# A change to a kernel

A Trainium2 kernel in raw Bass. Each change is traced through the code before it is run; then its result is given, and at the end why.

## The inputs

From the reference program:

~~~python
D_MODEL = 1024
BATCH = 1
SEQ = 256
DEPTH = 2
HEAD_DIM = 64
N_SB_HEADS = 12
SB_WIDTH = N_SB_HEADS * HEAD_DIM
N_MEM_HEADS = 4
MEM_WIDTH = N_MEM_HEADS * HEAD_DIM
MEM_TOKENS = 256
MIX_WIDTH = SB_WIDTH + MEM_WIDTH
POOL_WINDOWS = (2, 4, 8, 16)
N_POOL_GROUPS = len(POOL_WINDOWS)
POOL_WIDTH = SB_WIDTH
POOL_GROUP = POOL_WIDTH // N_POOL_GROUPS
D_FF = -(-8 * D_MODEL // (3 * 256)) * 256
SB_BLOCK = 128
N_A_LAYERS = DEPTH // 2
N_B_LAYERS = DEPTH - N_A_LAYERS
EPS = 1e-6
DEPTH_2 = 1
PLE_DIM = 256
RMS_EPS = 1e-6
A_HEAD_DIM = 64
A_HEADS = D_MODEL // 128
A_WIDTH = A_HEADS * A_HEAD_DIM
MOBA_BLOCK = 256
MOBA_TOPK = 3
Q_CHUNK = 16
REL_BUCKETS = 32
REL_MAX_EXACT = REL_BUCKETS // 2
REL_MAX_DIST = 128
B_HEAD_DIM = 64
B_HEADS = D_MODEL // 128
B_WIDTH = B_HEADS * B_HEAD_DIM
DECAY_RANK = 64
ICLR_RANK = 64
GN_EPS = 64e-5
A_COLS = 4 * A_WIDTH
RW_COLS = 4 * B_WIDTH + DECAY_RANK + ICLR_RANK
IN_COLS = A_COLS + RW_COLS + 2 * D_MODEL
_drawn_inputs = setup_inputs
def setup_inputs(seed=0):
    out = dict(first_inputs(seed))
    for name, value in second_inputs(seed + 1).items():
        if name != "x":
            out[name + "_2"] = value
    return out
def setup_inputs(seed=0):
    import zlib
    import numpy as np
    out = dict(_drawn_inputs(seed))
    spreads = {}
    factors = {'mem_norm': 8.0,
     'b_norm_mix': 6.059,
     'k_k_2': 13.474,
     'ln_x_b_2': 4.283,
     'kv_norm': 3.185,
     'b_norm_ffn': 4.811}
    for name, (base, spread) in spreads.items():
        noise = np.random.default_rng([zlib.crc32(name.encode()), seed]).standard_normal(out[name].shape)
        drawn = base * np.exp(spread * noise) if base else spread * noise
        out[name] = __import__('jax').numpy.asarray(drawn.astype(out[name].dtype))
    for name, factor in factors.items():
        out[name] = (out[name] * factor).astype(out[name].dtype)
    return out
~~~

## The kernel

This version passes the check below. Parts that the changes do not touch are left out, as marked.

~~~python
from contextlib import ExitStack
import numpy as np
import concourse.bass as bass
from concourse import mybir
from concourse.alu_op_type import AluOpType as ALU
ACT = mybir.ActivationFunctionType
F32 = mybir.dt.float32
F32R = mybir.dt.float32r
AX_X = mybir.AxisListType.X
P = 128
D = 1024
T = 256
KD = D // P
HALF = 64
# ... lines 15 to 20 left out
SCALE = HALF ** -0.5
# ... lines 22 to 40 left out
U_RW = U_DNB + N_DN
# ... lines 42 to 44 left out
U_QA = U_RW + 9
U_KA = U_QA + 2
U_VA = U_KA + 2
U_ZA = U_VA + 2
U_GATE = U_ZA + 2
U_PA = U_GATE + 8
U_PB = U_PA + 2
# ... lines 52 to 55 left out
UNIT = 16 * P
DN_TILES = KF // 2
DN_FIRST = [(0, 0), (1, 0), (0, 1), (1, 1)]
DN_REST = [(m, h) for m in range(2, KD) for h in range(2)]
SLOTS = 4
AHEAD = 2
def first_group(u):
    g = u
# ... lines 64 to 69 stand in the diff
for _name, _n in [("mem_norm", 8), ("a_norm_mix", 8), ("a_norm_ffn", 8), ("kv_norm", 8), ("b_norm_mix", 8),
                  ("b_norm_ffn", 8), ("final_norm", 8), ("g_pre_2", 8), ("g_post_2", 8), ("a_scale", 6),
                  ("mu_shift_2", 17), ("w0_2", 4), ("a0_2", 4), ("k_k_2", 4), ("k_a_2", 4), ("r_k_2", 4),
                  ("ln_x_w_2", 4), ("ln_x_b_2", 4)]:
    VEC[_name] = _at
    _at += _n
# ... lines 76 to 100 left out
def program(nc, io, out):
    ctx = ExitStack()
    with ctx:
        def sem(name):
            return ctx.enter_context(nc.semaphore(name))
        def sb(name, shape, dt=F32, scope=None):
            return (scope or ctx).enter_context(nc.sbuf_tensor(name, shape, dt))
        hi = sb("hi", [P, SLOTS, UNIT], F32R)
# ... lines 109 to 111 left out
        lo = sb("lo", [P, SLOTS, UNIT], F32R)
        X = sb("X", [P, KD, T])
        X2 = sb("X2", [P, 2, KD, T], F32R)
        XH, XL = X2[:, 0, :, :], X2[:, 1, :, :]
# ... lines 116 to 118 left out
        RS = sb("RS", [P, 2, T])
# ... lines 120 to 180 left out
        SGT = sb("SGT", [P, 16, T], F32, block2)
        YAH = sb("YAH", [P, 4, T], F32R, block2)
        YAL = sb("YAL", [P, 4, T], F32R, block2)
        ZA = sb("ZA", [P, 4, T], F32, block2)
# ... lines 185 to 191 left out
        QA = sb("QA", [P, 4, T], F32, early)
        KA = sb("KA", [P, 4, T], F32, early)
# ... lines 194 to 231 left out
        ps += [ctx.enter_context(nc.psum_tensor(f"ps{i}", [P, 512], F32)) for i in range(2, 6)]
        both = ctx.enter_context(nc.psum_tensor("ps67", [P, 2, 512], F32))
        ps += [both[:, 0, :], both[:, 1, :]]
        PROJ, STAT, LOG, TRA, OUTP = ps[0:2], ps[2], ps[3:5], ps[5], ps[6:8]
        DOWN = OUTP
        GATE_UP = (both, front)
        loaded = [sem(f"loaded{i}") for i in range(SLOTS)]
        vecs_in, x_in, mem_in, group_in = sem("vecs_in"), sem("x_in"), sem("mem_in"), sem("group_in")
        hi_ready, lo_ready = sem("hi_ready"), sem("lo_ready")
        unit_done = sem("unit_done")
# ... lines 242 to 247 stand in the diff
        hh_ready, hl_ready = sem("hh_ready"), sem("hl_ready")
        eh_ready, el_ready = sem("eh_ready"), sem("el_ready")
        gate_in, silu_done, h_done = sem("gate_in"), sem("silu_done"), sem("h_done")
        sq_done, stat_done, rv_done, rs_done = sem("sq_done"), sem("stat_done"), sem("rv_done"), sem("rs_done")
        const_done = sem("const_done")
        plain_done = sem("plain_done")
        pool_chain, dve_chain, act_chain = sem("pool_chain"), sem("dve_chain"), sem("act_chain")
# ... lines 255 to 275 left out
        kk_sq, kk_rv, kk_rn, bon_in, exp_done = sem("kk_sq"), sem("kk_rv"), sem("kk_rn"), sem("bon_in"), sem("exp_done")
        hats_done, own_max, own_exp, own_norm = sem("hats_done"), sem("own_max"), sem("own_exp"), sem("own_norm")
        own_y, yah_ready, yal_ready = sem("own_y"), sem("yah_ready"), sem("yal_ready")
        za_in, za_done, z_done, gates_in, gates_done = (sem("za_in"), sem("za_done"), sem("z_done"), sem("gates_in"),
# ... lines 280 to 307 left out
        plan = [("consts",), ("mem_in",), ("split", 1), ("mem_sum",), ("split", 2), ("unit_mk", 0), ("x_in",), ("unit_mv", 1),
                ("split", 3), ("x_square",), ("table",), ("x_sum",), ("pads",), ("unit_mk", U_MEMB), ("split", 4),
                ("unit_qm", U_IN), ("split", 5), ("hi", 6)]
        plan += [("unit_pool", U_IN + 1), ("logits", 0), ("logits", 1), ("lo", 6, 0), ("soft", 0), ("soft", 1), ("lo", 6, 1),
                 ("norm", 0), ("norm", 1), ("hi", 7), ("pool", 0)]
        plan += [("unit_pool", U_IN + 2), ("turn", 0), ("logits", 2), ("lo", 7, 0), ("soft", 2), ("lo", 7, 1), ("norm", 2),
                 ("hi", 8), ("pool", 1)]
        plan += [("unit_pool", U_IN + 3), ("pv", 0), ("turn", 1), ("logits", 3), ("lo", 8, 0), ("soft", 3), ("lo", 8, 1),
                 ("norm", 3), ("hi", 9), ("pool", 2)]
        plan += [("unit_mv", U_MVB), ("pv", 1), ("turn", 2), ("lo", 9, 0), ("grouped", 0), ("lo", 9, 1), ("grouped", 1), ("pv", 2),
# ... lines 318 to 334 left out
            plan += [("sblog", h + 2)] if ahead else []
            plan += [("out_part", 1, 0, 3, 6), ("out_part", 1, 1, 0, 6)] if h == NSB - 1 else []
            plan += [("sbpv", h // 2)] if h % 2 else []
            plan += [("bpv", 6), ("bpv", 7)] if h == 7 else []
        plan += [("out_part", n, m, 6, 7) for n in range(2) for m in range(2)]
        plan += [("out_part", n, m, 7, 8) for n in range(2) for m in range(2)]
# ... lines 341 to 346 stand in the diff
            return a.unsqueeze(1).to_broadcast([P, 2, T])
        def turns():
            return [0] * 8
        def z_bank(h):
            return LOG[0] if h % 2 == 0 else (LOG[1], TRA)[h // 2 % 2]
        def memory_bank(g):
# ... lines 353 to 361 left out
        second = [("rw_first",), ("unit_lr", U_LR), ("shift", 1), ("shift", 4), ("tanh",), ("unit_rw", U_RW + 3), ("keys_in",),
                  ("unit_rw", U_RW + 4), ("shift", 0), ("low",), ("kk",), ("unit_rw", U_RW + 5), ("mix_in",), ("kk_norm",), ("decays",),
                  ("unit_rw", U_RW + 6), ("keys",), ("exps",), ("unit_rw", U_RW + 7), ("shift", 2),
                  ("hats", 0), ("unit_rw", U_RW + 8), ("bonus",), ("hats", 1), ("bonus_out",), ("late", U_RW + 8), ("fill", U_QA, 0), ("fill", U_QA, 1)]
# ... lines 366 to 381 left out
        fills_ = [("fill", u, half, part) for u in range(U_QA + 1, U_PA) for half in range(2) for part in range(2)]
# ... lines 383 to 443 left out
        def _(sp):
# ... lines 445 to 450 left out
            def load(u, s, n):
                if not isinstance(u, int) or u >= SLOTS:
                    sp.wait_ge(unit_done, u - SLOTS + 1)
# ... lines 454 to 486 left out
        def _(pe):
# ... lines 488 to 490 left out
            def bank_free(g):
                if not isinstance(g, int) or g >= 2:
                    pe.wait_ge(evac_done, g - 1)
            def product(dst, wh, wl, xh, xl, first, last):
                nc.tensor.matmul(dst, wh, xh, start=first, stop=False, skip_group_check=True)
                nc.tensor.matmul(dst, wh, xl, start=False, stop=False, skip_group_check=True)
                return nc.tensor.matmul(dst, wl, xh, start=False, stop=last, skip_group_check=True)
            def wide_product(bank, wh, wl, x, first, last):
                nc.tensor.matmul(bank[:, 0:T], wl, x[:, 0, :], start=first, stop=False, skip_group_check=True)
                return nc.tensor.matmul(bank, wh, x, start=False, stop=last, skip_group_check=True)
            def channels(u, s, g, gp, rh, rl, k0=0, ready=None):
# ... lines 502 to 518 left out
                last.then_inc(unit_done, 1)
            def tokens(u, s, g, gp, rh, rl, k0=0, between=None):
# ... lines 521 to 535 left out
                last.then_inc(unit_done, 1)
# ... lines 537 to 613 left out
            def half(u, n):
# ... lines 615 to 633 left out
                if n == 1:
                    last.then_inc(unit_done, 1)
            def out_part(j, m, n0, n1):
# ... lines 637 to 649 left out
                if m == 1 and n1 == 8:
                    last.then_inc(unit_done, 1)
            def gu(u0):
# ... lines 653 to 655 left out
                def unit(u, s):
# ... lines 657 to 665 left out
                    last.then_inc(unit_done, 1)
# ... lines 667 to 669 left out
            def down(u0):
                layer = 0 if u0 == U_DNA else 1
                g0 = first_group(u0)
                def half(u, s, turn, h):
                    if h == 0:
                        if half_i[0] is None:
                            bank_free(g0 + turn)
                        else:
                            pe.wait_ge(evac_done, half_i[0] * 2 + (g0 + turn + 1))
# ... lines 679 to 689 left out
                    last.then_inc(unit_done, 1)
# ... lines 691 to 705 left out
            def logits(g):
                if g % 2:
                    return
                pe.wait_ge(evac_done, first_group(U_IN) + 1)
# ... lines 710 to 738 left out
            def grouped(b):
# ... lines 740 to 754 left out
                bank = (LOG[0], LOG[1], OUTP[0])[b]
# ... lines 756 to 766 left out
            def blogits(g):
                if g == 5:
                    return
                pe.wait_ge(evac_done, first_group(M_UNITS[0]) + 1)
# ... lines 771 to 796 left out
            def sbz(h):
                pe.wait_ge(evac_done, first_group(max(Q_UNITS[h // 4], K_UNITS[h // 4])) + 1)
# ... lines 799 to 817 left out
            def sbcum(h):
                z = z_bank(h)
                for part, ready, s in ((0, sb_upper, SPH[:, h % 2, :]), (1, sb_lower, SPL[:, h % 2, :])):
                    pe.wait_ge(ready, h + 1)
                    nc.tensor.matmul(z[:, 0:3 * P], ntri[:, :], s[:, :], start=False, stop=False, skip_group_check=True)
                    last = nc.tensor.matmul(z[:, 2 * P:3 * P], nones[:, :], s[:, 0:P], start=False, stop=part == 1,
                                            skip_group_check=True)
                last.then_inc(sb_cum, 1)
            def sbpv(pair):
                pe.wait_ge(sb_wt, 2 * pair + 2)
                pe.wait_ge(evac_done, first_group(V_UNITS[pair // 2]) + 1)
                bank = out_bank(f"s{pair}")
                for sj in range(2):
                    for h in (2 * pair, 2 * pair + 1):
                        q = HALF * (h % 2)
                        W, c = WT[:, h % 2, :], slice(h * HALF, (h + 1) * HALF)
                        if sj == 0:
                            nc.tensor.matmul(bank[q:q + HALF, 0:T], V[:, 0, c], W[:, P:3 * P], start=True, stop=False,
                                             skip_group_check=True)
                        else:
                            last = nc.tensor.matmul(bank[q:q + HALF, P:T], V[:, 1, c], W[:, 0:P], start=False, stop=True,
# ... lines 839 to 855 left out
                need(pe, taken[b], fills[b])
            def mm(dst, w, x, first=False, last=True):
                return nc.tensor.matmul(dst, w, x, start=first, stop=last, skip_group_check=True)
            def unit_rw(u):
                simple(XH, XL, 0, lambda u: from_x(32) if u == U_RW else None)(u)
            def fill(u, half, part=None):
# ... lines 862 to 877 stand in the diff
                            bank_free(g)
                        half_ready(u, 1)
                    for k in ks:
                        xh, xl = (r[:, k, half * P:(half + 1) * P] for r in (XH, XL))
                        wh, wl = (w[:, u % 4, k * T:(k + 1) * T] for w in (hi, lo))
                        dst = PROJ[g % 2][:, half * T:(half + 1) * T]
# ... lines 884 to 886 left out
                else:
                    if u == U_PA and half == 0:
# ... lines 889 to 894 left out
                if half == 1 and part != 0:
                    last.then_inc(unit_done, 1)
            def rows(u, g, n0, nk, rh, rl):
                bank_free(g)
                for m in range(2):
                    for k in range(nk):
                        c = slice((n0 + m * nk + k) * P, (n0 + m * nk + k + 1) * P)
                        last = product(PROJ[g % 2][:, m * T:(m + 1) * T], hi[:, u % 4, c], lo[:, u % 4, c],
# ... lines 903 to 908 left out
            def unit_lr(u):
                g = first_group(u)
                bank_free(g)
# ... lines 912 to 917 left out
                last.then_inc(unit_done, 1)
# ... lines 919 to 955 left out
                pe.wait_ge(kk_sq, 1)
                token_sums(TR, TMP, 4)
            def kk_norm():
                pe.wait_ge(rn_done, 1)
                to_channels((LOG0, LOG1))
            def bonus():
# ... lines 962 to 968 stand in the diff
                    for e, b in enumerate(OWN_LOG):
                        q = HALF * e
                        last = mm(ps[b][:, i * T:(i + 1) * T], QA[q:q + HALF, p, i * P:(i + 1) * P], KA[q:q + HALF, p, :], i == 0)
                        if i == 1:
                            last.then_inc(filled[b], 1)
            def mturn(h):
# ... lines 975 to 984 left out
            def mpv(p):
# ... lines 986 to 988 left out
                pe.wait_ge(evac_done, first_group(U_VA + 1) + 1)
# ... lines 990 to 999 left out
            def tok(g, kind):
                if (g, kind) == (0, 2):
                    pe.wait_ge(hats_done, 1)
# ... lines 1003 to 1010 left out
            def grams(g, wave):
                if (g, wave) == (0, 0):
                    pe.wait_ge(hats_done, 1)
# ... lines 1014 to 1195 left out
            def pair_of(u0, groups, ready):
                for k0, k1 in groups:
                    for u in (u0, u0 + 1):
# ... lines 1199 to 1209 left out
                        if k1 == KD:
                            last.then_inc(unit_done, 1)
# ... lines 1212 to 1218 left out
            def eup(j):
# ... lines 1220 to 1223 left out
                rows(U_EUP, first_group(U_EUP) + j, 4 * j, 2, PH, PL).then_inc(part_done if j < 3 else unit_done, 1)
            def unit_pb(u):
# ... lines 1226 to 1234 left out
                last.then_inc(unit_done, 1)
# ... lines 1236 to 1238 left out
            def unit_egate(u):
# ... lines 1240 to 1243 left out
                elif u == U_EGATE + 3:
                    g = first_group(u)
                    bank_free(g)
                    for m in range(2):
# ... lines 1248 to 1252 left out
                        last.then_inc(half_out if m == 0 else unit_done, 1)
# ... lines 1254 to 1272 left out
        def _(act):
            def split_hi(u, s, n):
# ... lines 1275 to 1281 left out
                nc.scalar.activation(hi[:, s, 0:h], raw[:, s, 0:h], ACT.Copy).then_inc(hi_ready, 1)
                if isinstance(u, int) and u == 1:
                    act.wait_ge(loaded[s], 16)
                nc.scalar.activation(hi[:, s, h:n], raw[:, s, h:n], ACT.Copy).then_inc(hi_ready, 1)
# ... lines 1286 to 1306 left out
            def split_tile(dst, src, gain, ready):
                kw = {"scale": gain} if gain is not None else {}
                nc.scalar.activation(dst, src, ACT.Copy, **kw).then_inc(ready, 1)
# ... lines 1310 to 1316 left out
            def mem_in_():
                nc.scalar.preload_act_table_set("sqrt_and_others")
                w = UNIT // 4
                def upper(n, into):
                    c = slice(n * w, (n + 1) * w)
                    nc.scalar.activation(hi[:, 0, c], raw[:, 0, c], ACT.Copy).then_inc(into, 1)
# ... lines 1323 to 1344 left out
            def unit_mv(u):
                g = first_group(u)
                act.wait_ge(rs_done, 1)
                act.wait_ge(unit_done, u + 1)
                act.wait_ge(evac_done, g)
# ... lines 1350 to 1352 left out
                last.then_inc(evac_done, 1)
# ... lines 1354 to 1370 left out
            def gu(u0):
                layer = 0 if u0 == U_GUA else 1
                m0 = N_GU * layer
                def lower_terms(u, s):
                    act.wait_ge(unit_done, u + 1)
                    nc.scalar.activation(GU[:, s % 2, :, :], GATE_UP[(s - u0) % 2][:, :, T:2 * T],
                                         ACT.Copy).then_inc(lower_in, 1)
# ... lines 1378 to 1381 left out
                def hidden(u, s):
# ... lines 1383 to 1389 left out
                    nc.scalar.activation(dst, src, ACT.Copy).then_inc(hh_ready, 1)
# ... lines 1391 to 1397 left out
            def down(u0):
                layer = 0 if u0 == U_DNA else 1
                def half(u, s, n, m):
                    if n:
                        split_hi(u + AHEAD, (s + AHEAD) % 4, n)
                    if m is not None:
# ... lines 1404 to 1409 left out
                        nc.scalar.activation(dst, src, ACT.Copy, scale=gain).then_inc(xh_ready, 1)
# ... lines 1411 to 1422 left out
            def esplit(part):
                c = VEC["b_norm_mix"]
                act.wait_ge(unit_done, U_K)
# ... lines 1426 to 1440 left out
            def turn(g):
                act.wait_ge(att_turned, g + 1)
                need(act, att_pv, g - 1)
                nc.scalar.activation(PTS[:, g % 2, :, :], TRA[:, :].rearrange("p (a b) -> p a b", a=2),
                                     ACT.Copy).then_inc(att_copied, 1)
            def pv(g):
                if g % 2:
                    act.wait_ge(att_pv, g + 1)
                    t = SBT + (g % 4) // 2
                    nc.scalar.activation(HH[:, t, :], OUTP[(g // 2) % 2][:, 0:T], ACT.Copy).then_inc(mh_ready, 1)
            def grouped(b):
                act.wait_ge(grouped_done, b + 1)
                bank = (LOG[0], LOG[1], OUTP[0])[b]
# ... lines 1454 to 1457 left out
            def log_table():
# ... lines 1459 to 1462 left out
                nc.scalar.activation(notbefore[:, :], first_mask[:, :], ACT.Copy).then_inc(sb_consts, 1)
            def half(u, n):
# ... lines 1465 to 1468 left out
                nc.scalar.activation(hi[:, v % 4, n * h:(n + 1) * h], raw[:, v % 4, n * h:(n + 1) * h],
                                     ACT.Copy).then_inc(hi_ready, 1)
# ... lines 1471 to 1480 left out
            def bturn(g):
                act.wait_ge(att_turned, g + 1)
                need(act, att_pv, g - 1)
                nc.scalar.activation(PTS[:, g % 2, :, :], memory_bank(g)[:, :].rearrange("p (a b) -> p a b", a=2),
                                     ACT.Copy).then_inc(att_copied, 1)
            def bpv(g):
                if g % 2:
                    act.wait_ge(att_pv, g + 1)
                    n = PAIRS.index(f"m{(g - 4) // 2}")
                    nc.scalar.activation(HH[:, tile_of(n), :], OUTP[n % 2][:, 0:T], ACT.Copy).then_inc(mh_ready, 1)
# ... lines 1491 to 1503 left out
            def sbpv(pair):
                act.wait_ge(sb_pv, 2 * pair + 2)
                n = PAIRS.index(f"s{pair}")
                nc.scalar.activation(HH[:, tile_of(n), :], OUTP[n % 2][:, 0:T], ACT.Copy).then_inc(mh_ready, 1)
# ... lines 1508 to 1514 left out
            def split_half(u, half):
                if u < N_UNITS:
                    h = UNIT // 2
                    if half == 0:
                        act.wait_ge(loaded[u % 4], 16 * (u // 4 + 1))
                    nc.scalar.activation(hi[:, u % 4, half * h:(half + 1) * h], raw[:, u % 4, half * h:(half + 1) * h],
# ... lines 1521 to 1527 stand in the diff
                    j = u - U_ZA
                    act.wait_ge(za_in, j + 1)
                    z = ZA[:, 2 * j:2 * j + 2, :]
                    nc.scalar.activation(z, z, ACT.Silu).then_inc(za_done, 1)
            def gate_sig(j0, j1):
                act.wait_ge(gates_in, j1)
                for j in range(j0, j1):
                    z = SGT[:, 2 * j:2 * j + 2, :]
# ... lines 1536 to 1541 left out
            def shift(part):
                if part != 3:
                    shift_in(part)
            def shift_in(part):
                a, b = (4 * part, 4 * part + 4) if part < 4 else (16, 17)
                act.wait_ge(evac_done, first_group(SHIFTS[part]) + 1)
# ... lines 1548 to 1550 left out
                for t in range(a, b):
                    c = VEC["mu_shift_2"] + t
                    last = nc.scalar.activation(shifted_to(part, t - a), C[:, t, 0:T], ACT.Copy, scale=vec[:, c:c + 1])
# ... lines 1554 to 1557 left out
            def keys_in():
                act.wait_ge(shifted, 1)
                for dst, f in ((KK, ACT.Copy), (TMP, ACT.Square)):
# ... lines 1561 to 1595 left out
            def exps():
                act.wait_ge(cum_done, 1)
                nc.scalar.activation(QA[:, :, :], CUM[:, :, :], ACT.Exp, scale=-DECAY).then_inc(exp_done, 1)
# ... lines 1599 to 1611 left out
            def mturn(h):
# ... lines 1613 to 1616 left out
                nc.scalar.activation(PTS[:, h % 2, :, :], ps[b][:, :].rearrange("p (a b) -> p a b", a=2),
                                     ACT.Copy).then_inc(taken[b], 1)
            pv_count = {}
            def mpv(p):
# ... lines 1621 to 1623 left out
                nc.scalar.activation(YAH[:, p, :], ZA[:, p, :], ACT.Copy).then_inc(yah_ready, 1)
            def tok(g, kind):
                b = TOK_BANK[kind]
                full(b)
                if kind < 3:
                    nc.scalar.activation(TOK[:, kind, :, :], ps[b][:, :].rearrange("p (q c) -> p q c", q=4),
                                         ACT.Copy).then_inc(taken[b], 1)
                else:
                    src = ps[b][:, :].rearrange("p (q h c) -> p h q c", q=4, h=2)
                    nc.scalar.activation(RHS[:, :, :, 0:HALF], src, ACT.Copy).then_inc(taken[b], 1)
            def grams(g, wave):
                skip(*GRAM_BANKS[wave], *((NC,) if wave == 0 else ()))
            def lv(g):
                full(LOG1)
                nc.scalar.activation(RHS[:, :, :, HALF:P], ps[LOG1][:, :].rearrange("p (h q c) -> p h q c", h=2, q=4),
                                     ACT.Copy).then_inc(taken[LOG1], 1)
# ... lines 1640 to 1643 left out
            def apply(g):
                full(NA)
                nc.scalar.activation(WU[:, 0, :, :], ps[NA][:, :].rearrange("p (q c) -> p q c", q=4),
                                     ACT.Copy).then_inc(taken[NA], 1)
                skip(NB)
                for par, b in enumerate((NC, TR)):
                    full(b)
                    nc.scalar.activation(MAT.rearrange("p l (i r) t -> p l i r t", r=2)[:, :, :, par, :],
                                         ps[b][:, 0:T].rearrange("p (l i t) -> p l i t", l=2, i=2),
                                         ACT.Copy).then_inc(taken[b], 1)
# ... lines 1654 to 1657 left out
            def yt(g):
                for par, b in enumerate((NB, NA)):
                    full(b)
                    y = KK[:, 2 * g:2 * g + 2, :].rearrange("p l (i r t) -> p l i r t", i=2, r=2)[:, :, :, par, :]
                    nc.scalar.activation(y, ps[b][:, 0:T].rearrange("p (l i t) -> p l i t", l=2, i=2),
                                         ACT.Copy).then_inc(taken[b], 1)
# ... lines 1664 to 1671 left out
            def gn4(g):
                act.wait_ge(yb_done, g + 1)
                act.wait_ge(filled[ST], pv_count[3])
                nc.scalar.activation(YBH[:, 2 * g:2 * g + 2, :], KK[:, 2 * g:2 * g + 2, :], ACT.Copy).then_inc(ybh_ready, 1)
# ... lines 1676 to 1690 left out
            def unit_out2(u):
# ... lines 1692 to 1695 left out
                if j < 3:
                    act.wait_ge(evac_done, first_group(u) + 1)
                    src = SGT[:, 8 + 2 * j:10 + 2 * j, :]
                else:
                    act.wait_ge(unit_done, u + 1)
                    src = PROJ[first_group(u) % 2][:, :].rearrange("p (a b) -> p a b", a=2)
                nc.scalar.activation(SGT[:, 2 * j:2 * j + 2, :], src, ACT.Square).then_inc(y_sq, 1)
# ... lines 1703 to 1706 left out
            def eup(j):
# ... lines 1708 to 1710 left out
                else:
                    act.wait_ge(unit_done, U_EUP + 1)
                act.wait_ge(evac_done, g + j)
                nc.scalar.activation(E[:, 2 * j:2 * j + 2, :], PROJ[(g + j) % 2][:, :].rearrange("p (a b) -> p a b", a=2),
                                     ACT.Copy).then_inc(evac_done, 1)
# ... lines 1716 to 1729 left out
            def unit_egate(u):
# ... lines 1731 to 1735 left out
                if j < 3:
                    act.wait_ge(unit_done, u + 1)
                    bank = PROJ[g % 2][:, :].rearrange("p (a b) -> p a b", a=2)
                    nc.scalar.activation(SIG[:, j % 2, :, :], bank, ACT.Sigmoid).then_inc(sig_done, 2)
                    return
                for m in range(2):
                    if m == 0:
                        act.wait_ge(half_out, 1)
                    else:
                        act.wait_ge(unit_done, u + 1)
# ... lines 1746 to 1763 left out
        def _(dve):
            chain = [0]
            def link(ins):
                chain[0] += 1
                ins.then_inc(dve_chain, 1)
                dve.wait_ge(dve_chain, chain[0])
# ... lines 1770 to 1791 left out
            def scaled(u, dst, n, factor=None, then=True):
                dve.wait_ge(unit_done, u + 1)
# ... lines 1794 to 1796 left out
                if factor is None:
                    nc.vector.tensor_tensor(dst, src, r, ALU.mult).then_inc(evac_done, 1)
                else:
                    nc.vector.scalar_tensor_tensor(dst, src, factor, r, ALU.mult, ALU.mult).then_inc(evac_done, 1)
                if then:
                    ahead(u)
            def mem_in_():
                w = UNIT // 4
                def lower_weight(n, after, count, into):
                    c = slice(n * w, (n + 1) * w)
                    dve.wait_ge(after, count)
                    nc.vector.tensor_tensor(lo[:, 0, c], raw[:, 0, c], hi[:, 0, c].bitcast(F32), ALU.subtract).then_inc(into, 1)
# ... lines 1809 to 1819 left out
            def sum_of(n):
# ... lines 1821 to 1825 left out
                nc.vector.tensor_tensor(ACC[:, n, :], SQ8[:, 0, :], SQ8[:, 1, :], ALU.add).then_inc(sums_done, 1)
# ... lines 1827 to 1844 left out
            def unit_mk(u):
# ... lines 1846 to 1848 left out
                else:
                    dve.wait_ge(evac_done, first_group(u))
# ... lines 1851 to 1853 left out
            def values(u, dst, n, then=True):
                dve.wait_ge(unit_done, u + 1)
                for i in range(2):
                    last = nc.vector.tensor_scalar(dst(i), bank_of(u)[:, i * T:(i + 1) * T], RSC[:, n % 2, i:i + 1], None, ALU.mult)
                last.then_inc(evac_done, 1)
# ... lines 1859 to 1869 left out
            def pool(j):
# ... lines 1871 to 1873 left out
                def add(dst, src, by, t0, t1):
# ... lines 1875 to 1877 left out
                dve.wait_ge(evac_done, first_group(u) + 1)
# ... lines 1879 to 1893 left out
            def grouped(b):
                bank = (LOG[0], LOG[1], OUTP[0])[b]
                for t in (2 * b, 2 * b + 1):
                    dve.wait_ge(mh_ready, 2 * b + 3)
                    c = VEC["a_scale"] + t
                    lower(HL[:, t, :], bank[:, (t % 2) * T:(t % 2 + 1) * T], vec[:, c:c + 1], HH[:, t, :]).then_inc(ml_ready, 1)
                dve.wait_ge(ml_ready, 2 * b + 3)
                dve.sem_inc(grouped_free, 1)
            def unit_out(u):
                layer = 0 if u < U_GUA else 1
                j = u - (U_OUTA, U_OUTB)[layer]
                if layer == 0 and j == 0:
                    dve.wait_ge(x_in, 16)
                    dve.wait_ge(evac_done, first_group(u))
                dve.wait_ge(unit_done, u + 1)
                src = bank_of(u).rearrange("p (a b) -> p a b", a=2)
                nc.vector.tensor_tensor(X[:, 2 * j, :], X[:, 2 * j, :], src[:, 0, :], ALU.add).then_inc(x_done, 1)
                nc.vector.tensor_tensor(X[:, 2 * j + 1, :], X[:, 2 * j + 1, :], src[:, 1, :], ALU.add).then_inc(x_done, 1)
                dve.wait_ge(x_done, 16 * layer + 2 * j + 2)
                dve.sem_inc(evac_done, 1)
# ... lines 1914 to 1919 left out
            def xlower(layer, m0):
                gain = VEC[("a_norm_ffn", "b_norm_ffn")[layer]]
                for m in (m0, m0 + 1):
                    dve.wait_ge(xh_ready, 8 + 16 * layer + m + 1)
                    lower(XL[:, m, :], X[:, m, :], vec[:, gain + m:gain + m + 1], XH[:, m, :]).then_inc(xl_ready, 1)
            def gu(u0):
# ... lines 1926 to 1930 left out
                def hidden_in(u, s):
                    dve.wait_ge(lower_in, u + (1 + m0 - u0))
                    banks = GATE_UP[(s - u0) % 2]
                    nc.vector.tensor_tensor(GU[:, s % 2, :, :], GU[:, s % 2, :, :], banks[:, :, 0:T],
                                            ALU.add).then_inc(evac_done, 1)
                    dve.wait_ge(evac_done, u + (g0 - u0 + 1))
# ... lines 1937 to 1961 left out
            def down(u0):
# ... lines 1963 to 1970 left out
                def half(u, s, n, m, turn):
                    odd = m is not None
                    if odd:
                        count = m + (8 + 16 * layer + 1)
                        dve.wait_ge(unit_done, u + 1)
                        upper, lower_ = (DOWN[turn][:, n * T:(n + 1) * T].rearrange("p (a b) -> p a b", a=1) for n in range(2))
                        nc.vector.tensor_tensor(tile(X, m), tile(X, m), upper, ALU.add).then_inc(x_part, 1)
                        dve.wait_ge(x_part, m + (8 * layer + 1))
                        nc.vector.tensor_tensor(tile(X, m), tile(X, m), lower_, ALU.add).then_inc(x_done, 1)
                        dve.wait_ge(x_done, count)
                        dve.sem_inc(evac_done, 1)
# ... lines 1982 to 2028 left out
            def pv(g):
                if g % 2:
# ... lines 2031 to 2035 left out
                    dve.sem_inc(att_out, 1)
# ... lines 2037 to 2058 left out
            def lower_pair(pair):
# ... lines 2060 to 2064 left out
                dve.sem_inc(sb_out, 1)
# ... lines 2066 to 2068 left out
            def sblog(h):
                dve.wait_ge(sb_ln, h + 1)
                S, SH, SL = (a[:, h % 2, :] for a in (SP, SPH, SPL))
                nc.vector.scalar_tensor_tensor(S, z_bank(h)[:, 0:3 * P], 0.0, LG[:, h % 2, :], ALU.max,
                                               ALU.add).then_inc(sb_sp, 1)
# ... lines 2074 to 2098 left out
            def rw_first():
                nc.vector.memset(C[:, :, 0:1], 0.0)
                a, b = VEC["mu_shift_2"], VEC["k_a_2"]
                nc.vector.tensor_scalar(rest[:, 0:17], vec[:, a:a + 17], -1.0, 1.0, ALU.mult, ALU.add)
                nc.vector.tensor_scalar(rest[:, 17:21], vec[:, b:b + 4], -1.0, 1.0, ALU.mult, ALU.add).then_inc(rest_done, 1)
# ... lines 2104 to 2107 left out
                take(U_RW, C[:, 4:6, 1:])
                ahead(U_RW + 1)
                take(U_RW + 1, C[:, 6:8, 1:])
            def take(u, dst, factor=None):
                dve.wait_ge(unit_done, u + 1)
                if factor is None:
                    ins = nc.vector.tensor_tensor(dst, halves(bank_of(u)), twice(RS[:, 1, :]), ALU.mult)
                else:
                    ins = nc.vector.scalar_tensor_tensor(dst, halves(bank_of(u)), factor, twice(RS[:, 1, :]), ALU.mult, ALU.mult)
                ins.then_inc(evac_done, 1)
            def unit_rw(u):
                j = RW_TILE[u]
                take(u, C[:, j:j + 2, 1:])
                if u != U_RW + 8:
                    ahead(u)
            def split_half(u, half):
                if u < N_UNITS:
                    h = UNIT // 2
                    part = slice(half * h, (half + 1) * h)
                    dve.wait_ge(hi_ready, u * 2 + 1 + half)
                    nc.vector.tensor_tensor(lo[:, u % 4, part], raw[:, u % 4, part], hi[:, u % 4, part].bitcast(F32),
                                            ALU.subtract).then_inc(lo_ready, 1)
            parts = [0]
            def part_end():
                parts[0] += 1
                dve.wait_ge(part_done, parts[0])
            def fill_split(u, half):
                split_half(u + AHEAD, half)
            def fill(u, half, part=None):
# ... lines 2137 to 2148 stand in the diff
                    for i in range(2):
# ... lines 2150 to 2165 stand in the diff
                    else:
                        dve.wait_ge(unit_done, u + 1)
                    j = 2 * (u - U_PA) + half
                    dve.wait_ge(gates_done, j + 1)
                    a = SGT[:, 2 * j:2 * j + 2, :]
                    nc.vector.tensor_tensor(a, halves(PROJ[(g + half) % 2][:, :]), a, ALU.mult).then_inc(evac_done, 1)
            def unit_lr(u):
                dve.wait_ge(unit_done, u + 1)
                nc.vector.tensor_tensor(C[:, 16, 1:], bank_of(u)[:, 0:T], RS[:, 1, :], ALU.mult).then_inc(evac_done, 1)
                ahead(u)
            shifts = [0]
            def shift(part):
                a, b = (4 * part, 4 * part + 4) if part < 4 else (16, 17)
                dve.wait_ge(evac_done, first_group(SHIFTS[part]) + 1)
                dve.wait_ge(mixed_in, shifts[0] + 1)
                for t in range(a, b):
                    last = nc.vector.scalar_tensor_tensor(C[:, t, 1:], C[:, t, 1:], rest[:, t:t + 1], shifted_to(part, t - a),
                                                          ALU.mult, ALU.add)
# ... lines 2184 to 2190 left out
            def decays():
# ... lines 2192 to 2194 left out
                for ct in range(4):
                    last = nc.vector.tensor_tensor_scan(CUM[:, ct, :], carry, SW[:, ct, :], 0.0, ALU.mult, ALU.add)
                link(last)
# ... lines 2198 to 2229 left out
            def hats(part):
# ... lines 2231 to 2234 left out
                else:
                    nc.vector.tensor_tensor(C[:, 4:8, 1:], C[:, 4:8, 1:], CUM[:, :, :], ALU.mult)
                    dve.wait_ge(exp_done, 4)
                    nc.vector.scalar_tensor_tensor(KK[:, :, :], KK[:, :, :], -1.0, SW[:, :, :], ALU.mult,
                                                   ALU.mult).then_inc(hats_done, 1)
# ... lines 2240 to 2244 left out
            def madd(h):
# ... lines 2246 to 2250 left out
                nc.vector.tensor_tensor(PR[:, e, :, :], halves(ps[b][:, :]), BI[:, e, :, ::-1],
                                        ALU.add).then_inc(taken[b], 1)
# ... lines 2253 to 2267 left out
            def mpv(p):
# ... lines 2269 to 2271 left out
                nc.vector.tensor_tensor(ZA[:, p, :], ps[b][:, 0:T], ZA[:, p, :], ALU.mult).then_inc(own_y, 1)
                dve.wait_ge(own_y, p + 1)
                dve.sem_inc(taken[b], 1)
                dve.wait_ge(yah_ready, p + 1)
                lower(YAL[:, p, :], ZA[:, p, :], None, YAH[:, p, :]).then_inc(yal_ready, 1)
# ... lines 2277 to 2284 left out
            def grams(g, wave):
# ... lines 2286 to 2293 left out
                if wave == 0:
# ... lines 2295 to 2301 left out
                    nc.vector.tensor_tensor(flat(MM), flat(MM), mask("eye", 8), ALU.add).then_inc(inverse_done, 1)
# ... lines 2303 to 2312 left out
            def level_n(g, lvl):
# ... lines 2314 to 2316 left out
                nc.vector.tensor_tensor(NN.rearrange("p h q c -> p h (q c)"), NN.rearrange("p h q c -> p h (q c)"), both[:, :, T:2 * T],
                                        ALU.add).then_inc(taken[NA], 1)
# ... lines 2319 to 2334 left out
            def scan(g, c):
# ... lines 2336 to 2339 left out
                dve.sem_inc(taken[b], 1)
            def sa(g):
                for hh, b in enumerate((NC, LOG1)):
                    full(b)
                    nc.vector.tensor_tensor(SAO[:, hh, :, :], quarters(ps[b][:, 0:T]), WU[:, hh, :, HALF:P],
                                            ALU.add).then_inc(taken[b], 1)
            def yt(g):
                skip(NB, NA)
            def gn(g):
                y = KK[:, 2 * g:2 * g + 2, :]
                full(GN)
                nc.vector.scalar_tensor_tensor(y, halves(ps[GN][:, :]), -1.0 / HALF, y, ALU.mult, ALU.add).then_inc(taken[GN], 1)
                dve.wait_ge(taken[GN], fills[GN])
                nc.vector.tensor_tensor(YQ[:, :, :], y, y, ALU.mult).then_inc(gn_sq, 1)
            def gn2(g):
                full(GN)
                nc.vector.tensor_scalar(NR[:, 0:8], ps[GN][:, 0:8], 1.0 / HALF, GN_EPS, ALU.mult, ALU.add).then_inc(taken[GN], 1)
# ... lines 2357 to 2375 left out
            def unit_pb(u):
                g = first_group(u)
                for half in range(2):
# ... lines 2379 to 2381 left out
                    else:
                        dve.wait_ge(unit_done, u + 1)
                    dve.wait_ge(gates_done, 8)
                    a, b = SGT[:, 2 * j:2 * j + 2, :], SGT[:, 8 + 2 * j:10 + 2 * j, :]
                    nc.vector.tensor_tensor(b, halves(PROJ[(g + half) % 2][:, :]), b, ALU.mult).then_inc(evac_done, 1)
                    dve.wait_ge(evac_done, g + half + 1)
                    nc.vector.tensor_tensor(a, a, b, ALU.add).then_inc(merged, 1)
                    split_half(u + AHEAD, half)
                    dve.wait_ge(merged, j + 1)
                    for m in (2 * j, 2 * j + 1):
                        dve.wait_ge(xh_ready, 40 + m + 1)
                        lower(XL[:, m, :], SGT[:, m, :], None, XH[:, m, :]).then_inc(xl_ready, 1)
# ... lines 2394 to 2396 left out
            def unit_out2(u):
                j = u - U_OUT2
                dve.wait_ge(unit_done, u + 1)
                if j == 3:
                    dve.wait_ge(y_sq, 4)
                nc.vector.tensor_copy(SGT[:, 8 + 2 * j:10 + 2 * j, :], halves(bank_of(u))).then_inc(evac_done, 1)
# ... lines 2403 to 2416 left out
            def post():
                dve.wait_ge(root_in, 1)
                dve.wait_ge(h_ready, 8)
                def lower_of(m):
                    dve.wait_ge(xh_ready, 48 + m + 1)
                    lower(XL[:, m, :], X[:, m, :], None, XH[:, m, :]).then_inc(xl_ready, 1)
                for m in range(KD):
# ... lines 2424 to 2426 left out
                    nc.vector.tensor_tensor(X[:, m, :], X[:, m, :], SGT[:, 8 + m, :], ALU.add).then_inc(y_done, 1)
# ... lines 2428 to 2431 left out
            def unit_egate(u):
                j = u - U_EGATE
                dve.wait_ge(evac_done, first_group(u))
                for m0, m1 in ((0, 2),) if j < 3 else ((0, 1), (1, 2)):
                    s = SIG[:, j % 2, m0:m1, :]
                    dve.wait_ge(sig_done, 2 * j + m1)
                    if m1 == 2:
                        dve.sem_inc(evac_done, 1)
                    link(nc.vector.tensor_tensor(s, s, E[:, 2 * j + m0:2 * j + m1, :], ALU.mult))
                    x = X[:, 2 * j + m0:2 * j + m1, :]
                    nc.vector.tensor_tensor(x, x, s, ALU.add).then_inc(out_ready, m1 - m0)
# ... lines 2443 to 2461 left out
        def _(pool):
            chain = [0]
            def link(ins):
                chain[0] += 1
                ins.then_inc(pool_chain, 1)
                pool.wait_ge(pool_chain, chain[0])
# ... lines 2468 to 2643 left out
~~~

## The check

Each version is built for the chip and then run in the instruction-level simulator with its race detector on. The run must end, and the outputs must be finite and agree with the reference within bounds. A version can fail by a data race, a semaphore race, a deadlock, NaN or inf, wrong values, a read of memory that it has not written, or a refusal by the build. The simulator fills memory that was never written with NaN and refuses most reads of bytes that still belong to an earlier tile. The race detector takes semaphore waits and drains, with what follows from them, as order. Queue order serves between TensorE's matmuls and transposes, except in the row-tile case below; on another engine it does not order a compute instruction's write after an earlier compute instruction's read, whatever the distance. It also counts as data races, when nothing orders them, two engines on one PSUM bank and 32-partition quadrant, reads included; two matmuls from different row tiles of one tiling mode into one bank and quadrant; and two Pool instructions in which different Q7 cores both read or both write the same 16 partitions, the cores being counted from each operand's start partition. A wait on an engine's compute instruction covers its earlier compute instructions. Most reads of SBUF or PSUM bytes last written under another tensor's name are refused, padding included.

## Change 1, to the kernel above

~~~diff
--- before.py
+++ after.py
@@ -64,6 +64,7 @@
     for u0 in (U_DNA, U_DNB):
         g -= max(0, min(u - u0, N_DN)) - max(0, min(u - u0, N_DN)) // 2
     g += 3 * max(0, min(u - U_EUP, 1)) + max(0, min(u - U_PA, 4))
+    g += max(0, min(u - U_QA, U_VA - U_QA)) + max(0, min(u - U_ZA, U_PA - U_ZA))
     return g
 VEC = {}
 _at = 0
@@ -242,6 +243,7 @@
         evac_done = sem("evac_done")
         x_done = sem("x_done")
         lower_in = sem("lower_in")
+        tile_done, tile_lower = sem("tile_done"), sem("tile_lower")
         x_part = sem("x_part")
         xh_ready, xl_ready = sem("xh_ready"), sem("xl_ready")
         mh_ready, ml_ready = sem("mh_ready"), sem("ml_ready")
@@ -341,6 +343,15 @@
         plan += [("unit_out", U_OUTB + n) for n in range(4)]
         plan += [("xsplit", 1), ("gu", U_GUB), ("down", U_DNB)]
         LOG0, LOG1, TR, OUT0, OUT1, ST = 3, 4, 5, 6, 7, 2
+        def wide_fill(u):
+            return U_QA <= u < U_VA or U_ZA <= u < U_PA
+        def tile_count(u, half):
+            n = u - U_QA if u < U_VA else u - U_ZA + U_VA - U_QA
+            return 2 * n + half + 1
+        def tile_made(u, half):
+            for u0, tiles_ in ((U_GATE, SGT), (U_ZA, ZA), (U_KA, KA), (U_QA, QA)):
+                if u >= u0:
+                    return tiles_[:, 2 * (u - u0) + half, :]
         def shifted_to(part, n):
             return SGT[:, 12 + n, :] if part == 3 else SHT[:, n, :]
         def twice(a):
@@ -862,16 +873,16 @@
                 g = first_group(u)
                 ks = range(KD) if part is None else range(part * KD // 2, (part + 1) * KD // 2)
                 first = not part
-                gate = U_GATE <= u < U_PA or U_QA <= u < U_VA or U_ZA <= u < U_GATE
-                if gate:
+                if wide_fill(u):
                     if first:
-                        if half == 0:
-                            bank_free(g)
+                        bank_free(g + half)
                         half_ready(u, half)
                     for k in ks:
                         c = slice((half * KD + k) * P, (half * KD + k + 1) * P)
-                        last = product(PROJ[g % 2][:, half * T:(half + 1) * T], hi[:, u % 4, c], lo[:, u % 4, c],
-                                       XH[:, k, :], XL[:, k, :], half == 0 and k == 0, k == KD - 1)
+                        last = wide_product(PROJ[(g + half) % 2], hi[:, u % 4, c], lo[:, u % 4, c], X2[:, :, k, :],
+                                            k == 0, k == KD - 1)
+                    if half == 0 and part != 0:
+                        last.then_inc(tile_done, 1)
                 elif U_VA <= u < U_ZA:
                     if first:
                         if half == 0:
@@ -962,7 +973,7 @@
                 pe.wait_ge(bon_in, 1)
                 head_sums(TMP)
             def mlog(p):
-                pe.wait_ge(evac_done, first_group(U_KA + 1) + 1)
+                pe.wait_ge(evac_done, first_group(U_KA + 1) + 2)
                 for b in OWN_LOG:
                     claim(b)
                 for i in range(2):
@@ -1521,7 +1532,18 @@
                                          ACT.Copy).then_inc(hi_ready, 1)
             def fill_split(u, half):
                 split_half(u + AHEAD, half)
+            def lower_terms(u, half):
+                if u == U_QA and half == 0:
+                    act.wait_ge(hats_done, 1)
+                if half == 0:
+                    act.wait_ge(tile_done, tile_count(u, 0) // 2 + 1)
+                else:
+                    act.wait_ge(unit_done, u + 1)
+                bank = PROJ[(first_group(u) + half) % 2]
+                nc.scalar.activation(tile_made(u, half), bank[:, T:2 * T], ACT.Copy).then_inc(tile_lower, 1)
             def fill(u, half, part=None):
+                if wide_fill(u) and part != 0:
+                    lower_terms(u, half)
                 if not U_QA < u < U_PA:
                     split_half(u + AHEAD, half)
                 if half and part != 0 and U_ZA <= u < U_GATE:
@@ -2137,12 +2159,17 @@
                 if not U_QA < u < U_PA and (u, half) != (U_QA, 1):
                     split_half(u + AHEAD, half)
                 g = first_group(u)
-                if u < U_PA and half == 0 or part == 0:
+                if U_VA <= u < U_ZA and half == 0 or part == 0:
                     return
-                if u < U_KA:
-                    take(u, QA[:, 2 * (u - U_QA):2 * (u - U_QA) + 2, :], SCALE)
-                elif u < U_VA:
-                    take(u, KA[:, 2 * (u - U_KA):2 * (u - U_KA) + 2, :])
+                if wide_fill(u):
+                    dve.wait_ge(tile_lower, tile_count(u, half))
+                    t = tile_made(u, half)
+                    link(nc.vector.tensor_tensor(t, t, PROJ[(g + half) % 2][:, 0:T], ALU.add))
+                    nc.vector.scalar_tensor_tensor(t, t, SCALE if u < U_KA else 1.0, RS[:, 1, :], ALU.mult,
+                                                   ALU.mult).then_inc(evac_done, 1)
+                    if u >= U_ZA and half:
+                        dve.wait_ge(evac_done, g + 2)
+                        dve.sem_inc(za_in if u < U_GATE else gates_in, 1)
                 elif u < U_ZA:
                     j = u - U_VA
                     dve.wait_ge(unit_done, u + 1)
@@ -2150,16 +2177,6 @@
                         last = nc.vector.tensor_scalar(VA[:, i, j * T:(j + 1) * T], bank_of(u)[:, i * T:(i + 1) * T],
                                                        RSC[:, 1, i:i + 1], None, ALU.mult)
                     last.then_inc(evac_done, 1)
-                elif u < U_GATE:
-                    j = u - U_ZA
-                    take(u, ZA[:, 2 * j:2 * j + 2, :])
-                    dve.wait_ge(evac_done, g + 1)
-                    dve.sem_inc(za_in, 1)
-                elif u < U_PA:
-                    j = u - U_GATE
-                    take(u, SGT[:, 2 * j:2 * j + 2, :])
-                    dve.wait_ge(evac_done, g + 1)
-                    dve.sem_inc(gates_in, 1)
                 else:
                     if half == 0:
                         part_end()
~~~

### Trace

1. The diff, in order:
   - `first_group` adds one extra group for each of the four QA/KA units and the ten ZA/GATE units.
   - Two new semaphores, `tile_done` and `tile_lower`.
   - Helpers `wide_fill`, `tile_count`, `tile_made`.
   - PE `fill`: each half of a wide unit takes its own PROJ bank through `wide_product`, and half 0 raises `tile_done`.
   - `mlog`: the `evac_done` target becomes `+ 2`.
   - ScalarE: a new `lower_terms` copies `bank[:, T:2*T]` to QA, KA, ZA or SGT.
   - VectorE `fill`: adds `bank[:, 0:T]`, scales by `RS[:, 1, :]`, and raises `evac_done` once per half. The `take` branches for QA, KA, ZA and GATE go.

2. Group numbers. Let `first_group(U_QA)` be G. The wide range gives U_QA = G, U_QA+1 = G+2, U_KA = G+4, U_KA+1 = G+6, U_VA = G+8, U_VA+1 = G+9, U_ZA = G+10, U_ZA+1 = G+12, U_GATE = G+14, U_GATE+7 = G+28, U_PA = G+30. The clamped terms total 4 and 10, so groups after the fills move by 14 and keep their bank parity. VectorE raises `evac_done` twice per wide unit and once per VA unit: 8 + 2 + 4 + 16 = 30. The count agrees with U_PA.

3. Could a bank be overwritten before evacuation? `bank_free(g + half)` waits for `evac_done` at `g + half - 1`. For U_QA half 0 that is G-1, so group G-2 in the same bank is out. Half 1 waits for G, so U_RW+8's group is out. U_QA+1 half 0 waits for G+1, which needs U_QA half 0's final `scalar_tensor_tensor`. VA keeps `bank_free(g)` at half 0: U_VA waits for G+7, so group G+6 is out. The last wide half, U_GATE+7 half 1, group G+29, waits for G+28. Each wait names the group two back, so this closes.

4. Arithmetic in the bank. `wide_product` first writes `wl` times `x[:, 0, :]` to columns 0 to 255 with `start=first`. The Trainium skill's PSUM page states that such a first matmul clears the bits of the whole 2 KiB bank over the written quadrants. The following `wh` matmul over 512 columns then adds in columns 0 to 255 and overwrites columns 256 to 511, whose bits are clear. For k = 1 to 7 both halves accumulate. Columns 0 to 255 hold wl·xh + wh·xh, and columns 256 to 511 hold wh·xl. Their sum is the old three-term product. Splitting by `part` gives k 0–3 and 4–7, with `k == 0` only in part 0. The moving operand `X2[:, :, k, :]` is 2 × 256 = 512 columns, one bank. The values agree.

5. Semaphore counts. `tile_done` rises on half 0 when `part != 0`, once per wide unit. `tile_count(u, 0) // 2 + 1` with n = 0 is 1; n = 4 (U_ZA) gives 9 // 2 + 1 = 5; n = 13 gives 27 // 2 + 1 = 14. All match PE's sequence. Half 1 waits for `unit_done` at u+1, raised by the unchanged line at half 1. `tile_lower` runs 1, 2, … 28; U_ZA half 0 expects 9, after eight QA/KA copies. `tile_lower` has one incrementing engine and in-order counts, so no other increment can meet the wait.

6. Can ScalarE and VectorE meet in the bank, or PE with either? ScalarE waits for the last matmul of its half, VectorE waits for `tile_lower` on ScalarE's copy, and PE returns only after `evac_done` on the second VectorE instruction. While ScalarE reads half 0's bank, PE writes the other PROJ bank. No two engines share the bank unordered.

7. VectorE body. The `tensor_tensor` takes one PSUM input and one SBUF input, within the one-PSUM-input rule. `link` waits on `dve_chain` before the in-place multiply, closing the same-engine read-after-write. The multiply takes two SBUF inputs, `t` and `RS`, both starting at partition 0. SCALE applies for u < U_KA and 1.0 otherwise, as in the removed branches. The early return now covers only VA half 0 and part 0; PA half 0 goes to its own branch, as before.

8. Removed waits. The old ZA and GATE branches waited for `evac_done` at g+1 and raised `za_in` or `gates_in` once per unit. The new code waits for g+2 at half 1, which is both tiles, and raises once. ScalarE's Silu for ZA waits for `za_in` at j+1; its `lower_terms` for that half is called earlier in the same `fill`, so VectorE is not starved. `mlog` waits for `first_group(U_KA + 1) + 2` = G+8, the whole of KA's second unit, and QA with it.

9. Does ScalarE now overwrite data still in use? QA holds `exps` output that the hats consume. `lower_terms` waits for `hats_done` at 1 before the first copy; that increment sits on the last VectorE instruction of `hats(1)`, and covers VectorE's earlier reads. A Pool read of QA would lie in the lines left out. For SGT, shift part 3 uses tiles 12 to 15, which U_GATE+6 and +7 write. By then PE has waited for `evac_done` of many later VectorE evacuations before raising `tile_done`, so the shift reads are covered if that shift precedes those fills, as its input unit suggests. Earlier uses of KA and ZA are not printed; the same `evac_done` path stands before their first copy. Each tile is written by ScalarE under its own name before VectorE reads it.

10. Could the new ScalarE waits close a cycle? At U_QA half 0, ScalarE waits for `hats_done`, then `tile_done` 1. PE needs U_QA's weights, split two units ahead, and `evac_done`, raised by VectorE before this step. VectorE's `split_half` at (U_QA, 0) waits for `hi_ready`, which ScalarE raises after the copy; VectorE reaches it after `hats(1)`, so the signal ScalarE needs is already issued. `("late", U_RW + 8)` precedes the fill and supplies U_QA+1. For later units the placement of `fill_split` is left out. Each printed dependence points to the same plan step or an earlier one, and PE's fill needs nothing from ScalarE's later steps, so no printed cycle forms.

11. Weighing. The counts, bank ownership and arithmetic close on printed lines. The riskiest new access is ScalarE's first copy into QA, closed against VectorE by `act.wait_ge(hats_done, 1)`. The residue is an unseen reader of QA, KA or SGT on another engine, or an unseen wait on an old group target. The forecast is a pass.

Verdict before the run: it passes the check (chance of passing: 80 in 100).

### Result

The version passed the check. It also gave the right result on a Trainium2 chip.

## Why change 1 passed

A near version failed with a data race:

~~~text
RaceCondition: Single-core race (core 0)
WRITE(QA) without proper synchronization with prior op READ(QA) which is DVE instruction #701, but this WRITE is only synchronized with DVE instructions through #695.
Prior Instruction I-9344 : DVE TensorTensor wait:S[exp_done]>=3 out=[dt.float32@C_set+1:[[4369, 128], [257, 4], [1, 256]]] in=[dt.float32@C_set+1:[[4369, 128], [257, 4], [1, 256]], dt.float32@QA_set:[[1024, 128], [1, 1024]]] op=AluOpType.mult  update:S[dve_chain]++1
[cut]
~~~

From that version to this one:

~~~diff
--- before.py
+++ after.py
@@ -1534,4 +1534,6 @@
                 split_half(u + AHEAD, half)
             def lower_terms(u, half):
+                if u == U_QA and half == 0:
+                    act.wait_ge(hats_done, 1)
                 if half == 0:
                     act.wait_ge(tile_done, tile_count(u, 0) // 2 + 1)
~~~

The tight spot is the first `lower_terms` copy into QA. Before the change VectorE filled QA through `take`; now `lower_terms` writes it with `nc.scalar.activation(tile_made(u, half), bank[:, T:2 * T], ACT.Copy)`. QA still holds the `exps` output, which VectorE reads in the multiply that the message names.

Without the two differing lines, the message says the WRITE(QA) was ordered only through DVE #695, while DVE #701, a `TensorTensor` multiplying C by QA after `exp_done` reaches 3, still read it. `tile_done` gives only the order PE has gathered, likely from bank and weight waits that end at #695.

`act.wait_ge(hats_done, 1)` closes this. The printed `hats(1)` branch puts `.then_inc(hats_done, 1)` on the KK multiply, gated by `exp_done` at 4. By the check's rule, a wait on an engine's compute instruction covers its earlier compute instructions, so #701, likely in the left-out `hats(0)` branch, is covered. One wait at (U_QA, 0) suffices for QA, since later copies follow it on ScalarE.

In the earlier kernel reader and writer were both VectorE, and the reader raised `dve_chain`, on which `link` makes VectorE wait.

The trace in hindsight. Step 9 decided it: it asked whether ScalarE overwrites QA in use and closed it with the `hats_done` wait, the line the near version lacked. The recounted groups G to G+30, the 30 evacuations, the `tile_done` targets 1, 5 and 14, and the `tile_lower` target 9 all stand.

Step 9 rested on left-out lines for a Pool read of QA, earlier uses of KA and ZA, and the SGT shift reads; step 10 rested on them for the later `fill_split` calls. The simulator pass settles those for the check: no race was reported and the run ended. The chip run gave the right result, reported separately. The near version on a chip was not run.

To carry over. When the write that refills a tile moves from the engine that reads its old contents to another engine, find a wait on the new writer that covers the last such read; a wait on the matmul feeding the copy may carry only older order.
